# A change to a kernel

A Trainium2 kernel in raw Bass. Each change is traced through the code before it is run; then its result is given, and at the end why.

## The inputs

From the reference program:

~~~python
D_MODEL = 1024
BATCH = 1
SEQ = 2048
DEPTH = 1
CHUNK = 64
N_META = 16
N_MIXERS = 3
POOL_WINDOWS = (2, 4, 8, 16)
N_POOL_GROUPS = len(POOL_WINDOWS)
POOL_GROUP = D_MODEL // N_POOL_GROUPS
N_HEADS = 8
HEAD_DIM = D_MODEL // N_HEADS
KV_LATENT = D_MODEL // 4
IDX_HEADS = 8
IDX_DIM = 64
TOPK_MAX = 256
Q_BLOCK = 128
CONV_WIDTH = 3
D_FF = -(-8 * D_MODEL // (3 * 256)) * 256
B_PROJ = D_MODEL + KV_LATENT + IDX_HEADS * IDX_DIM + IDX_DIM + IDX_HEADS
ALPHA = (2.0 * DEPTH) ** 0.25
BETA = (8.0 * DEPTH) ** -0.25
LN_EPS = 1e-5
kernel_name = "hybrid_pool_dsa_shortconv_deepnorm_trunk"
_drawn_inputs = setup_inputs
def setup_inputs(seed: int = 0) -> dict:
    key = jax.random.key(seed)
    ks = iter(jax.random.split(key, 32))
    n_a, n_b, n_c = _n_of_kind(0), _n_of_kind(1), _n_of_kind(2)
    def nrm(shape, scale):
        return jax.random.normal(next(ks), shape, jnp.float32) * scale
    def near_one(shape):
        return 1.0 + nrm(shape, 0.02)
    d = D_MODEL
    return {
        "x": nrm((BATCH, SEQ, d), 1.0),
        "meta": nrm((N_META, d), 1.0),
        "a_w_in": nrm((n_a, d, d), d ** -0.5),
        "a_w_group": nrm((n_a, N_POOL_GROUPS, POOL_GROUP, POOL_GROUP), POOL_GROUP ** -0.5),
        "a_scale": near_one((n_a, d)),
        "a_w_out": nrm((n_a, d, d), BETA * d ** -0.5),
        "b_w_in": nrm((n_b, d, B_PROJ), d ** -0.5),
        "b_w_uk": nrm((n_b, N_HEADS, HEAD_DIM, KV_LATENT), HEAD_DIM ** -0.5),
        "b_w_uv": nrm((n_b, N_HEADS, KV_LATENT, HEAD_DIM), KV_LATENT ** -0.5),
        "b_w_out": nrm((n_b, d, d), BETA * d ** -0.5),
        "c_w_in": nrm((n_c, d, 3 * d), d ** -0.5),
        "c_conv": nrm((n_c, CONV_WIDTH, d), CONV_WIDTH ** -0.5),
        "c_w_out": nrm((n_c, d, d), BETA * d ** -0.5),
        "ln_mix_g": near_one((DEPTH, d)),
        "ln_mix_b": nrm((DEPTH, d), 0.02),
        "ffn_w_gu": nrm((DEPTH, d, 2 * D_FF), d ** -0.5),
        "ffn_w_down": nrm((DEPTH, D_FF, d), BETA * D_FF ** -0.5),
        "ln_ffn_g": near_one((DEPTH, d)),
        "ln_ffn_b": nrm((DEPTH, d), 0.02),
    }
def setup_inputs(seed=0):
    import zlib
    import numpy as np
    out = dict(_drawn_inputs(seed))
    spreads = {}
    factors = {'meta': 8.0, 'a_scale': 6.832, 'ln_mix_b': 2.743, 'ln_ffn_g': 2.882, 'ln_ffn_b': 2.903}
    for name, (base, spread) in spreads.items():
        noise = np.random.default_rng([zlib.crc32(name.encode()), seed]).standard_normal(out[name].shape)
        drawn = base * np.exp(spread * noise) if base else spread * noise
        out[name] = __import__('jax').numpy.asarray(drawn.astype(out[name].dtype))
    for name, factor in factors.items():
        out[name] = (out[name] * factor).astype(out[name].dtype)
    return out
~~~

## The kernel

This version passes the check below. Parts that the changes do not touch are left out, as marked.

~~~python
import functools
import math
from contextlib import ExitStack
import concourse.bass as bass
from concourse import mybir
F32 = mybir.dt.float32
F32R = mybir.dt.float32r
ALU = mybir.AluOpType
ACT = mybir.ActivationFunctionType
P = 128
TOK = 512
CW = 256
# ... lines 13 to 18 left out
H = max(WINDOWS)
KB = 1024
NP = 7
def trunk(nc, x, x_t, meta_t, w_in, first_t, second_t, w_group_t, w_out, mix_g, mix_b, w_gu, w_down, ffn_g, ffn_b,
          out, fold_dram, h_dram, hf_dram, af_dram, wt_dram, a22_dram, ft_dram):
    SEQ, D = x.shape
    N_META = meta_t.shape[2]
    JF = w_gu.shape[0]
    KT = D // P
    BLOCKS = SEQ // TOK
    TT = TOK // P
    PAIRS = D // CW
    HALVES = D // TOK
    KC = KT // 2
    MIXC = KT // KC
    CHUNK = KT * CW
    assert KT == 8 and PAIRS == GROUPS == TT == HALVES * MIXC and N_META == H and CHUNK == KC * TOK == 2 * D
# ... lines 36 to 45 left out
    def c_in(h, i):
        return MIX0 + h * HALF_CHUNKS + i
# ... lines 48 to 59 left out
    Q = 32
    QT = P // Q
    assert QT == 4 and D // QT == KT * Q
# ... lines 63 to 65 left out
    with ExitStack() as ctx:
        def sb(name, shape, dt=F32):
            return ctx.enter_context(nc.sbuf_tensor(name, shape, dt))
        def sem(name):
            return ctx.enter_context(nc.semaphore(name))
# ... lines 71 to 76 left out
        mov = [at(f"mov{n}", R0 + off * KB, [P, KT, 2, TOK], F32R) for n, off in enumerate((32, 0))]
        ring = [[at(f"ring{h}{n}", R0 + off * KB, [P, 2, KC, TOK], F32R) for n, off in enumerate(offs)]
                for h, offs in enumerate(((32, 48), (16, 0)))]
        group_t = at("group_t", R0, [P, GROUPS, 2, TOK], F32R)
        idle = at("idle", R0 + 16 * KB, [P, TOK], F32R)
        first = at("first", R0 + 18 * KB, [P, 3 * KT + 2 * TOK])
        second = at("second", R0 + 24 * KB, [P, 2 * TOK])
        fold_st = at("fold_st", R0 + 64 * KB, [P, GROUPS, 2, D])
        d11, d21, d12, e3, d22 = (at(f"d{n}", R0 + (64 + 8 * n) * KB, [P, KC, TOK]) for n in range(5))
# ... lines 86 to 93 left out
        hist = at("hist", G0 + 5 * KB, [P, KT, H])
        meta_sb = at("meta_sb", G0 + 6 * KB, [P, KT, N_META])
        meta_rows = at("meta_rows", G0 + 7 * KB, [P, CW])
        zm = [at(f"zm{n}", off, [P, TT, D]) for n, off in enumerate((Z0, N0))]
        gb = at("gb", GB0, [P, 2, D])
        meta_s = at("meta_s", N0, [P, KT, P], F32R)[:]
        st_mix = [at(f"st_mix{n}", R0 + off * KB, [P, 4, KC, P]) for n, off in enumerate((80, 88))]
        ss_mix = at("ss_mix", R0 + 96 * KB, [P, 4, KC, P])
        nat_gu = at("nat_gu", N0, [P, 2, QT, D // QT])
        st_gu = at("st_gu", Z0, [P, 4, KC, P])
        ss_gu = at("ss_gu", Z0 + 8 * KB, [P, 4, KC, P])
        FA_AT = (32, 48, 64, 80, 96, 0, 16)
        fa = [[at(f"fa{i}", R0 + FA_AT[i] * KB, [P, 2, TT, KC, P], F32R) for i in range(NP)]]
        fa.append([at("fb0", Z0, [P, 2, TT, KC, P], F32R)])
        fa[1] += [at(f"fb{i}", R0 + FA_AT[i - 1] * KB, [P, 2, TT, KC, P], F32R) for i in range(1, NP)]
        fs = [at(f"fs{n}", off, [P, TT, KC, P]) for n, off in enumerate((N0, V0, G0))]
        wf = at("wf", W0, [P, 8, 2, KC, P], F32R)
        wr = at("wr", X0, [P, 2, 4, KC * P])
        u2 = [at(f"u2{n}", off, [P, TOK]) for n, off in enumerate((X0 + 16 * KB, X0 + 18 * KB, X0 + 20 * KB, G0 + 8 * KB))]
        wt = at("wt", X0 + 16 * KB, [P, 3, KC * P])
# ... lines 114 to 118 left out
        dt_raw = [at(f"dt_raw{e}", off, [P, 4, TOK // 2]) for e, off in enumerate((GB0, V0))]
        dt_t = [at(f"dt_t{e}", off + 4 * KB, [P, 4, TOK // 2]) for e, off in enumerate((GB0, V0))]
# ... lines 121 to 131 left out
        ident = sb("ident", [P, P])
        parts = sb("parts", [P, N_META])
        mix_gb_sb = sb("mix_gb_sb", [P, 2 * KT])
# ... lines 135 to 142 left out
        acc = ctx.enter_context(nc.psum_tensor("acc", [P, 6, TOK], F32))
        turn = ctx.enter_context(nc.psum_tensor("turn", [P, 2, TOK], F32))
# ... lines 145 to 148 left out
        z_landed = [[sem(f"z_landed{e}{j}") for j in range(TT)] for e in range(2)]
# ... lines 150 to 154 left out
        rows_stored = [[sem(f"rows_stored{e}{j}") for j in range(TT)] for e in range(2)]
# ... lines 156 to 159 left out
        pair_landed = [sem("pair_landed0"), sem("pair_landed1")]
        st_stored = [sem("st_stored0"), sem("st_stored1")]
# ... lines 162 to 174 left out
        mix_gb_kept = sem("mix_gb_kept")
# ... lines 176 to 206 left out
        d_lo_ready = sem("d_lo_ready")
# ... lines 208 to 212 left out
        added = sem("added")
# ... lines 214 to 220 left out
        normed = sem("normed")
# ... lines 222 to 227 left out
        turn_done = sem("turn_done")
        turn_taken = sem("turn_taken")
        ss_made = sem("ss_made")
# ... lines 231 to 254 left out
        group_sb = zm[0][:, 0:2, :].rearrange("p a d -> p (a d)")
        scale_sb = first[:, 0:KT]
        mix_g_sb, mix_b_sb = (mix_gb_sb[:, n * KT:(n + 1) * KT] for n in range(2))
        FINE = 2
# ... lines 259 to 271 left out
        def group_raw(n):
            return (first[:, 3 * KT:3 * KT + TOK], second[:, TOK:], group_sb[:, GROUP_PIECE[n]])[n]
        def wout_raw(grp, e, cols):
            if grp == 0 and (e, cols.start) == (0, 0):
                return first[:, 3 * KT + TOK:]
# ... lines 277 to 279 left out
        def x_raw(b, i):
            return zm[0][:, i] if b == 0 and i >= 2 else nat[:, i % 2]
        def raw_of(c, slot):
            return raw_first[:] if c == c_in(0, 0) else raw[:, slot]
        def after_fold(c):
            return c - (GROUPS - 1)
        LAST = BLOCKS - 1
        LAST_HALF = LAST // 2
        MIX_END = c_mix(LAST_HALF, NP - 1) + 1
        def mov_of(b):
            return mov[b in (1, 2)]
# ... lines 291 to 297 left out
        A_BANK = (acc[:, 4, :], acc[:, 5, :], turn[:, 0, :], turn[:, 1, :])
# ... lines 299 to 304 left out
        def added_by(h, t, m):
            return h * HALF_ADDS + ADDED[t] + (2 if t == 3 else 1) * (m + 1)
# ... lines 307 to 311 left out
        def out_is_done(eng, h, t, m):
            if m < TT - 1:
                eng.wait_ge(out_done, (NP * h + t) * (TT - 1) + m + 1)
            else:
                eng.wait_ge(chunk_done, mix_done(h, t))
        def bank(n, which):
            return acc[:, 3 * (n % 2) + which, :]
# ... lines 319 to 331 stand in the diff
        def form_place(q):
            half, i = form_of(q)
            return fa[1][0] if q == NP else fa[half][i]
        FS_SLOT = (1, 2, 1, 2, 1, 2, 1, 0, 1, 0, 1, 0, 1, 0)
        def fs_uses(q):
            return FS_SLOT[:q].count(FS_SLOT[q])
        def fs_holder(q):
# ... lines 339 to 347 left out
        FORM_HI.update({(HALF_UNITS - 1, place): NP + q for place, q in ((1, 2), (3, 3), (5, 4), (6, 5))})
# ... lines 349 to 354 left out
        TF_STEP = [{n: v for v, n in enumerate(units)} for units in TF_UNITS]
# ... lines 356 to 364 left out
        def turned_in(n):
            step, at_ = (n - TURN0) // 3, (n - TURN0) % 3
            return (TT + step, 2 * at_) if n >= TURN0 and step < TT and at_ < 2 else (None, None)
# ... lines 368 to 372 left out
        def down_bank(k):
            return acc[:, k % 8, :] if k % 8 < 6 else turn[:, k % 8 - 6, :]
# ... lines 375 to 379 left out
        def _(sp):
            def load_chunk(c, slot, src):
                if c == c_in(0, 1):
                    sp.wait_ge(wout_lo_ready, wout_before(GROUPS))
                elif c > c_in(0, 1):
                    sp.wait_ge(w_lo_ready, after_fold(c - 2))
                for t in (2, 3, 5, 6):
                    if c == c_mix(0, t):
                        sp.wait_ge(ft_stored, 16 * KC)
                src = src.rearrange("p a b -> p (a b)")
                sp.dma_start(raw_of(c, slot)[:, 0:src.shape[1]], src).then_inc(raw_landed[slot], 16)
# ... lines 391 to 400 left out
            def load_x(b, i):
                if b == 1 and i < 2:
                    sp.wait_ge(x_lo_ready, i + 1)
                elif b:
# ... lines 405 to 408 left out
            def load_z(b, j):
                e = b % 2
                if b >= 2:
                    sp.wait_ge(rows_stored[e][j], 16)
                    sp.wait_ge(turn_done, TT * (j + 1))
                elif not e:
# ... lines 415 to 418 left out
                sp.dma_start(zm[e][:, j, :], x_rows[:, b * TT + j, :]).then_inc(z_landed[e][j], 16)
            def store_h(b, j):
                sp.wait_ge(normed, b * TT + (LAST_ROWS.index(j) if b == LAST else j) + 1)
                sp.dma_start(h_rows[:, b * TT + j, :], zm[b % 2][:, j, :]).then_inc(rows_stored[b % 2][j], 16)
# ... lines 423 to 432 left out
            def store_fold(grp):
                sp.wait_ge(fold_a_staged, grp + 1)
                sp.wait_ge(fold_b_staged, grp + 1)
                for ct in range(2):
                    k = 2 * ORDER.index(grp) + ct
                    dst = fold_dram.rearrange("(n c) p k t -> c k p n t", n=HALVES)[k // KC, k % KC]
                    src = fold_st[:, grp, ct, :].rearrange("p (n t) -> p n t", n=HALVES)
                    sp.dma_start(dst, src).then_inc(fold_stored[grp % 2], 16)
            def load_group2():
                sp.dma_start(group_sb[:, GROUP_PIECE[2]], w_group_t).then_inc(group2_landed, 16)
            def w_down_cols(w, step):
                half = slice(step % 2 * (TOK // 2), (step % 2 + 1) * (TOK // 2))
                return w[:, :, step // 2, half].rearrange("b p n -> p b n")
            def load_tform(e, v):
                if v:
                    sp.wait_ge(tf_made[e], 4 * v)
                elif e == 0:
                    for j in LAST_ROWS[0:2]:
                        sp.wait_ge(rows_stored[1][j], 2 * 16)
# ... lines 452 to 454 left out
            def store_tform(e, v):
                sp.wait_ge(tf_made[e], 4 * (v + 1))
                sp.dma_start(w_down_cols(wt_dram, e * TF_COUNT[0] + v), dt_t[e][:]).then_inc(tf_stored[e], 16)
            def load_pair(pi, a):
                half, j = pi // TT, pi % TT
                if pi == TT:
                    sp.wait_ge(fa_lo, NP)
# ... lines 462 to 472 stand in the diff
                    for n in range(2):
                        sp.wait_ge(st_stored[n], 16 * TT // 2 * (half + 1))
                    sp.wait_ge(ss_stored, 16 * TT * (half + 1))
                if FS_SLOT[q] == 1 and q >= NP:
                    sp.wait_ge(tf_stored[1], 16 * TF_COUNT[1])
                if fs_holder(q) is not None:
                    sp.wait_ge(fa_lo, fs_holder(q) + 1)
                elif q < 2:
# ... lines 481 to 490 left out
            def load_unit(n):
                if n == 0:
                    sp.wait_ge(w_lo_ready, after_fold(MIX_END - 2))
                elif n == 1:
# ... lines 495 to 510 left out
            def store_s(j):
                sp.wait_ge(s_made, 4 * j + 4)
                for t, src in ((3, sx[:, 0]), (5, sx[:, 1]), (2, sa[:, 0]), (4, sa[:, 1])):
                    sp.dma_start(af_dram[t, :, :, j, :].rearrange("m p t -> p m t"),
                                 src.rearrange("p h t -> p (h t)").rearrange("p (m t) -> p m t", t=P)
                                 ).then_inc(s_stored, 16)
            def load_dw(t, q):
# ... lines 518 to 524 left out
                if blk is None:
                    tforms_stored(sp)
                src = w_down[blk] if blk is not None else wt_dram[{2: 2, 3: 0, 5: 1, 6: 3}[t]]
                sp.dma_start(dwr[:, w % 2, 0:n, :], src[:, DP[q]:DP[q] + n, :]).then_inc(dwr_landed[w % 2], 16)
# ... lines 529 to 538 left out
            def load_mgb():
                sp.wait_ge(fa_lo, 2 * NP)
                for n, v in enumerate((mix_g, mix_b)):
# ... lines 542 to 564 left out
            sp.dma_start(first[:], first_t).then_inc(first_landed, 16)
# ... lines 566 to 573 left out
            load_chunk(c_in(0, 0), 0, w_in[0])
# ... lines 575 to 577 left out
            load_chunk(c_in(0, 1), 1, w_in[1])
            store_fold(1)
            def load_in(h, i):
                load_chunk(c_in(h, i), c_in(h, i) % 2, w_in[i])
            def load_mix(h, t):
                load_chunk(c_mix(h, t), c_mix(h, t) % 2, mix_weights(t))
# ... lines 584 to 590 left out
            load_in(0, 2)
            store_ft(0)
            load_ft(1)
            load_in(0, 3)
# ... lines 595 to 601 left out
            load_mix(0, 0)
            load_z(1, 0)
            load_z(1, 1)
            load_mix(0, 1)
            load_z(1, 2)
            load_z(1, 3)
            load_mix(0, 2)
            load_x(2, 0)
            load_x(2, 1)
            load_mix(0, 3)
            load_mix(0, 4)
            load_x(2, 2)
            load_mix(0, 5)
            load_x(2, 3)
            load_mix(0, 6)
            load_in(1, 0)
            load_x(3, 0)
            load_x(3, 1)
# ... lines 620 to 641 stand in the diff
            load_mix(1, 3)
            load_form(2)
            load_mix(1, 4)
            load_form(3)
            load_mix(1, 5)
            load_mix(1, 6)
            load_form(4)
# ... lines 649 to 654 left out
            for n in range(UNITS):
# ... lines 656 to 675 left out
                if turned_in(n + 1)[1] == 0:
                    load_pair(turned_in(n + 1)[0], 1)
                if turned_in(n)[1] == 0:
                    load_pair(turned_in(n)[0], 0)
# ... lines 680 to 708 left out
            for k in range(DSTEPS):
# ... lines 710 to 720 left out
                if k == MT:
                    sp.wait_ge(g_first_stored, 16)
                    sp.wait_ge(s_made, 4)
                    for q, v in enumerate((ffn_g, ffn_b)):
# ... lines 725 to 727 left out
                elif 3 <= k < 7:
# ... lines 729 to 746 left out
        def _(pool):
            def sub(out_, a, b):
                return nc.gpsimd.tensor_tensor(out_, a, b, ALU.subtract)
            def rstd_of(s):
                pool.wait_ge(var_ready, s + 1)
                if s:
                    pool.wait_ge(normed, s * TT)
# ... lines 754 to 781 left out
            def pair_sums(pi):
                st, ss = st_of(pi), ss_of(pi)
                if pi == 0:
                    pool.wait_ge(d_lo_ready, NP)
                pool.wait_ge(turn_taken, 2 * (4 * pi + 4))
# ... lines 787 to 789 left out
                nc.gpsimd.tensor_tensor(ss[:, 0], a21, a22, ALU.add).then_inc(ss_made, 1)
                sub(ss[:, 2], a11, a21).then_inc(ss_made, 1)
                pool.wait_ge(ss_made, 4 * pi + 1)
                sub(ss[:, 1], ss[:, 0], a11).then_inc(ss_made, 1)
                pool.wait_ge(ss_made, 4 * pi + 3)
                sub(ss[:, 3], a12, ss[:, 1]).then_inc(ss_made, 1)
                pool.wait_ge(ss_made, 4 * pi + 4)
# ... lines 797 to 832 left out
            nc.gpsimd.memset(ident[:], 0.0).then_inc(ident_zero, 1)
            pool.wait_ge(ident_zero, 1)
            nc.gpsimd.affine_select(out=ident[:], in_=ident[:], compare_op=ALU.not_equal, fill=1.0, base=0,
                                    pattern=[[-1, P]], channel_multiplier=1).then_inc(ident_ready, 1)
            pool.wait_ge(ident_ready, 1)
            nc.gpsimd.tensor_tensor(parts[:], ident[:, 0:N_META], ident[:, LO_AT:LO_AT + N_META], ALU.add).then_inc(ident_ready, 1)
# ... lines 839 to 842 left out
            for k in range(KC):
# ... lines 844 to 878 left out
                nc.gpsimd.tensor_tensor(zz, zz, hs[:, m % 2], ALU.add).then_inc(h2_added, 1)
            for r in range(2 * MT):
                pool.wait_ge(var_ready, BLOCKS + r + 1)
                nc.gpsimd.tensor_tensor(rstd[:, r:r + 1], var_eps[:, r:r + 1], minus_half[:, 0:1], ALU.pow
                                        ).then_inc(rstd_ready, 1)
        @block.tensor
        def _(pe):
# ... lines 886 to 901 stand in the diff
                    for k in range(KT):
                        if before is not None and m == 0:
                            before(k)
                        for n3, (a, v) in enumerate(PARTS):
                            mm = nc.tensor.matmul(acc[:, 2 * banks + m, :], w[:, a, k, m * P:(m + 1) * P],
                                                  x_of[:, k, v, :], start=k == 0 and n3 == 0,
# ... lines 908 to 915 stand in the diff
                pe.wait_ge(d_lo_ready, NP * h + t + 1)
                w = split[:, c % 2].rearrange("p s (k n) -> p s k n", n=TOK)
                for m in range(TT):
                    if t == 0 and h == 0 and m < 2:
# ... lines 920 to 926 stand in the diff
                        pe.wait_ge(added, added_by(h, 1, m))
                    elif t == 4:
                        pe.wait_ge(added, added_by(h, 3, m))
                    elif t == 6:
                        pe.wait_ge(added, added_by(h, 5, m))
                    bank_ = (A_BANK if t in (0, 1, 3, 4) else B_BANK)[m]
                    for k in range(KC):
                        for n3, (v, a) in enumerate(PARTS):
                            mm = nc.tensor.matmul(bank_, ring[h][t % 2][:, v, k, m * P:(m + 1) * P], w[:, a, k, :],
                                                  start=t in (0, 3) and k == 0 and n3 == 0,
                                                  stop=k == KC - 1 and n3 == 2, skip_group_check=True)
                    mm.then_inc(out_done if m < TT - 1 else chunk_done, 1)
            pe.wait_ge(idle_zero, 1)
            for _ in range(9):
                nc.tensor.matmul(turn[:, 1, :], idle[:, 0:P], idle[:], start=True, stop=True)
# ... lines 942 to 944 left out
            for grp in range(GROUPS):
                w = split[:, grp % 2].rearrange("p s (e n) -> p s e n", e=2)
                gt = group_t[:, grp].rearrange("p s (e c) -> p s e c", e=2)
                for ct in range(2):
# ... lines 949 to 951 left out
                    for e in range(2):
                        for n in range(HALVES):
                            part = wout_before(grp) + ((HALVES * e + n if grp < FINE else e) + 1)
                            for n3, (a, v) in enumerate(((0, 0), (1, 0), (0, 1))):
                                if ct == 0 and n3 == 0:
                                    pe.wait_ge(wout_hi_ready, part)
                                    pe.wait_ge(group_hi_ready, min(grp + 1, 3))
                                elif ct == 0 and n3 == 1:
                                    pe.wait_ge(group_lo_ready, min(grp + 1, 3))
                                elif ct == 0:
                                    pe.wait_ge(wout_lo_ready, part)
                                mm = nc.tensor.matmul(acc[:, 2 * (q % 3) + n, :], gt[:, a, e, ct * P:(ct + 1) * P],
                                                      w[:, v, e, n * TOK:(n + 1) * TOK],
                                                      start=e == 0 and n3 == 0, stop=e == 1 and n3 == 2)
                    mm.then_inc([fold_done, chunk_done][ct], 1)
            def meta_products(i):
                chunk_is_split(c_in(0, i))
# ... lines 969 to 972 left out
                for k in range(KT):
                    for a in range(2):
                        mm = nc.tensor.matmul(acc[:, 4, 0:CW], meta_s[:, k, :], w[:, a, k, :],
                                              start=k == 0 and a == 0, stop=k == KT - 1 and a == 1)
                mm.then_inc(meta_rows_done, 1)
            def meta_features(i):
# ... lines 979 to 983 left out
                for m in range(2):
                    mm = nc.tensor.matmul(acc[:, 5, m * H:(m + 1) * H], meta_rows[:, m * P:(m + 1) * P], parts[:],
                                          start=True, stop=True)
                mm.then_inc(meta_u_done, 1)
            def mixer_block(h):
                def x_is_split(k):
                    if k % 2 == 0:
                        pe.wait_ge(x_lo_ready, k // 2 + 1)
                for p, (e, i) in enumerate(STEPS):
                    b = 2 * h + e
                    first = h == 0 and e == 0
                    if p in (0, 2) and not (first and p == 0):
                        pe.wait_ge(x_lo_ready, b * PAIRS + PAIRS)
                    if first:
                        meta_products(i)
                    if p >= 2:
                        pe.wait_ge(u_staged, 2 * PAIRS * h + p - 1)
                    elif first:
# ... lines 1002 to 1012 stand in the diff
                mixer_block(h)
                for t in range(NP):
                    outward(h, t)
            def product(n, i):
                half = n // HALF_UNITS
                pe.wait_ge(wf_lo, NP * n + i + 1)
                if n == 0:
# ... lines 1020 to 1024 left out
                        pe.wait_ge(a22_landed, 16)
                if i == 0 and n >= 2:
                    if n % 2 == 0:
                        pe.wait_ge(gate_done, 4 * (n // 2 - 1) + 1)
                    else:
                        pe.wait_ge(up_done, 3 * (n // 2 - 1) + 1)
                elif i == 0:
# ... lines 1032 to 1038 stand in the diff
                    pe.wait_ge(b_seeded, n + 1)
                if i == 4:
                    pe.wait_ge(c_seeded, n + 1)
                if i == 6:
                    pe.wait_ge(c22_made, n + 1)
                dst = (bank(n, 0), bank_d, bank(n, 1), bank(n, 0), bank(n, 1), bank(n, 2), bank(n, 1))[i]
                slot = (NP * n + i) % 8
                for k in range(KC):
                    for n3, (a, v) in enumerate(PARTS):
                        mm = nc.tensor.matmul(dst, wf[:, slot, a, k, :], fa[half][i][:, v, :, k, :],
                                              start=i < 2 and k == 0 and n3 == 0, stop=k == KC - 1 and n3 == 2,
                                              skip_group_check=True)
                mm.then_inc(prod_done, 1)
# ... lines 1052 to 1054 left out
            for k in range(DSTEPS):
# ... lines 1056 to 1059 left out
                elif t == NP - 1:
                    pe.wait_ge(z_copied, MT + m + 1)
                elif t >= 2:
                    pe.wait_ge(taken, taken_by(t - 1, m))
                elif m == 3:
                    pe.wait_ge(up_done, 3 * 2 * JF)
                elif m == 0:
                    pe.wait_ge(gate_done, 4 * 2 * JF)
                elif m == 6:
                    pe.wait_ge(s5_taken, UNITS)
                for p in range(JF):
                    if m == 0:
                        pe.wait_ge(dw_lo, JF * t + p + 1)
                    slot = (JF * t + p) % 16
                    for n3, (v, a) in enumerate(PARTS):
                        mm = nc.tensor.matmul(down_bank(k), da[k % 3][:, v, p, :], dw[:, slot, a, :],
                                              start=t < NP - 1 and p == 0 and n3 == 0, stop=p == JF - 1 and n3 == 2,
                                         skip_group_check=True)
                    if m == MT - 1 and p < JF - 1:
                        mm.then_inc(dw_used, 1)
                mm.then_inc(down_done, 1)
        def dw_slot_free(eng, v):
            if v < 16:
                eng.wait_ge(prod_done, NP * UP_LAST + 2 + v // 4)
            elif (v - 16) % JF == JF - 1:
# ... lines 1085 to 1088 left out
        def _(act):
            def split_hi(c, slot, kn=CHUNK):
                act.wait_ge(raw_landed[slot], (c - slot) * 8 - 8 * (GROUPS - 2))
                act.wait_ge(chunk_done, used_up(c - 2))
                nc.scalar.copy(split[:, slot, 0, 0:kn], raw_of(c, slot)[:, 0:kn]).then_inc(w_hi_ready, 1)
            def x_hi(b, i):
                if b == 0 and i >= 2:
                    act.wait_ge(x_late_landed[i % 2], 16)
                else:
                    act.wait_ge(nat_landed[i % 2], 16 * (2 * b + i // 2 + 1) - (16 if b else 0))
                if i == 0 and b:
# ... lines 1100 to 1130 stand in the diff
                    store_turned(pi)
            def stage_u(b, i):
                act.wait_ge(chunk_done, in_done(b, i))
                if b or i:
                    act.wait_ge(d_ready, staged_by(b, i) - 1)
                nc.scalar.mul(staged(), pair(i % 2), 1.0 / WINDOWS[ORDER[i]]).then_inc(u_staged, 1)
            def d_hi(h, t):
# ... lines 1138 to 1155 left out
            def wout_hi(grp):
                for n, (e, cols) in enumerate(WOUT_PIECES[grp]):
                    if grp == 0 and n == 0:
                        act.wait_ge(first_landed, 16)
                    elif grp == 0:
# ... lines 1161 to 1184 left out
            split_hi(c_in(0, 0), 0)
# ... lines 1186 to 1189 left out
            split_hi(c_in(0, 1), 1)
# ... lines 1191 to 1196 left out
            def form_hi(q):
# ... lines 1198 to 1201 left out
                elif half and q > NP:
                    act.wait_ge(prod_done, NP * (HALF_UNITS - 1) + i)
                elif half:
                    for m in range(2):
                        act.wait_ge(st_stored[m], 16 * TT)
                    act.wait_ge(ss_stored, 16 * 2 * TT)
                elif i < 2:
                    act.wait_ge(chunk_done, in_done(LAST, PAIRS - 1))
                elif i == 2:
                    act.wait_ge(d_lo_ready, NP * LAST_HALF + 4)
                    act.wait_ge(sd_made, 7 * (LAST_HALF + 1))
                elif i < 5:
                    act.wait_ge(d_lo_ready, NP * LAST_HALF + (6 if i == 3 else NP))
                elif i == 5:
                    act.wait_ge(chunk_done, mix_done(LAST_HALF, NP - 2))
                else:
                    act.wait_ge(chunk_done, mix_done(LAST_HALF, NP - 1))
                nc.scalar.copy(form_place(q)[:, 0], fs[FS_SLOT[q]][:]).then_inc(fa_hi, 1)
            def unit_hi(n, i):
# ... lines 1221 to 1226 left out
                elif held < -4:
                    act.wait_ge(chunk_done, mix_done(LAST_HALF, NP - 2))
                else:
                    act.wait_ge(chunk_done, mix_done(LAST_HALF, NP - 1))
                nc.scalar.copy(wf[:, (NP * n + i) % 8, 0].rearrange("p k n -> p (k n)"), w_source(n, i)
                               ).then_inc(wf_hi, 1)
            def norm(s, j):
                act.wait_ge(shift_ready, s + 1)
                zz = zm[s % 2][:, j, :]
                nc.scalar.activation(zz, zz, ACT.Identity, bias=shift[:, j:j + 1],
                                     scale=rstd[:, j:j + 1]).then_inc(normed, 1)
            def mixer_block(h):
                for p, (e, i) in enumerate(STEPS):
                    b = 2 * h + e
                    c = c_in(h, 0) + {0: 1, 3: 2, 4: 3, 7: 4}.get(p, 0)
                    if c > c_in(h, 0) and c != c_in(0, 1):
                        split_hi(c, c % 2)
                    if p >= 1:
                        stage_u(2 * h + STEPS[p - 1][0], STEPS[p - 1][1])
# ... lines 1246 to 1264 stand in the diff
                    if c < MIX_END:
                        split_hi(c, c % 2)
                    if t == 0:
                        stage_u(2 * h + 1, PAIRS - 1)
                    if 1 <= t < NP - 1:
                        d_hi(h, t + 1)
                    if h == 0 and t in (0, 1, 2, 4):
# ... lines 1272 to 1285 left out
                    if t == NP - 1:
                        for j in range(TT if h == 0 else 2):
                            norm(2 * h, j)
# ... lines 1289 to 1295 left out
            def gate_out(jj, q, src):
# ... lines 1297 to 1300 left out
                elif q == 0 and jj:
# ... lines 1302 to 1305 left out
                nc.scalar.activation(g_of(jj)[:, q, :], src, ACT.Silu).then_inc(gate_done, 1)
# ... lines 1307 to 1316 left out
            def act_form_hi(k):
# ... lines 1318 to 1320 left out
                elif k == 2:
# ... lines 1322 to 1330 left out
            def new_form(n, place):
                if (n, place) in FORM_HI:
                    form_hi(FORM_HI[n, place])
            for n in range(UNITS):
# ... lines 1335 to 1342 left out
                if n == 0:
                    act.wait_ge(added, added_by(LAST_HALF, NP - 1, 1))
# ... lines 1345 to 1359 left out
                if n == 0:
                    norm(LAST - 1, 2)
                    norm(LAST - 1, 3)
                if n in (2, 3):
                    for j in LAST_ROWS[2 * (n - 2):2 * (n - 1)]:
                        norm(LAST, j)
# ... lines 1366 to 1368 left out
                if nxt:
# ... lines 1370 to 1373 left out
                    if turned_in(n)[1] == 2:
                        scale_turned(turned_in(n)[0], 0)
# ... lines 1376 to 1394 left out
                if turned_in(n)[1] == 2:
                    scale_turned(turned_in(n)[0], 1)
# ... lines 1397 to 1430 left out
        def _(dve):
            def split_lo(c, slot, kn=CHUNK):
                dve.wait_ge(w_hi_ready, after_fold(c))
                nc.vector.tensor_tensor(split[:, slot, 1, 0:kn], raw_of(c, slot)[:, 0:kn],
                                        f32(split[:, slot, 0, 0:kn]), ALU.subtract).then_inc(w_lo_ready, 1)
            def x_lo(b, i):
                dve.wait_ge(x_hi_ready, b * PAIRS + (i + 1))
                nc.vector.tensor_tensor(mov_of(b)[:, 2 * i:2 * i + 2, 1, :], x_raw(b, i).rearrange("p (k t) -> p k t", k=2),
                                        f32(mov_of(b)[:, 2 * i:2 * i + 2, 0, :]), ALU.subtract).then_inc(x_lo_ready, 1)
            LINKS = [1 + int(math.log2(w)) if w > 2 else 1 for w in (WINDOWS[g] for g in ORDER)]
            LINKS_BLOCK = sum(LINKS)
            def pool(b, i):
# ... lines 1443 to 1449 left out
                if b == 1 and i == 2:
                    dve.wait_ge(ft_made, 4 * KC)
                if b == 2 and i == 0:
                    dve.wait_ge(sd_made, 7)
                if b == 2 and i == 2:
                    dve.wait_ge(st_stored[0], 16 * TT // 2)
                    dve.wait_ge(ss_made, 4 * (TT - 1))
# ... lines 1457 to 1475 left out
            def d_sums(h, i):
                lo, hi = (slice(n * KC // 2, (n + 1) * KC // 2) for n in range(2))
                ks = (lo, hi)[i % 2]
                dve.wait_ge(d_ready, staged_by(2 * h + 1, i))
                if i == 0:
                    if h == 0:
                        dve.wait_ge(ft_stored, 16 * KC)
                    else:
                        dve.wait_ge(st_stored[1], 16 * TT // 2)
                        dve.wait_ge(ss_made, 4 * TT)
# ... lines 1486 to 1491 left out
                dve.wait_ge(d_lo_ready, NP * h + 1)
                nc.vector.tensor_tensor(d11[:, ks], d21[:, ks], d11[:, ks], ALU.subtract).then_inc(sd_made, 1)
            def d_s4(h):
                dve.wait_ge(sd_made, 7 * h + 6)
                dve.wait_ge(d_lo_ready, NP * h + 2)
                nc.vector.tensor_tensor(d12[:], d12[:], d11[:], ALU.subtract).then_inc(sd_made, 1)
            def d_lo(h, t):
                dve.wait_ge(d_hi_ready, NP * h + t + 1)
                nc.vector.tensor_tensor(ring[h][t % 2][:, 1], FORM_D[t][:], f32(ring[h][t % 2][:, 0]), ALU.subtract
                                        ).then_inc(d_lo_ready, 1)
            def row_half(h, t, m):
                e, cols = {1: (0, 0), 3: (1, 1), 4: (0, 1), 5: (1, 1), 6: (1, 0)}[t]
                return zm[e][:, m, cols * TOK:(cols + 1) * TOK]
            def add_rows(h, t, tiles=range(TT)):
                for m in tiles:
                    rows_ = row_half(h, t, m)
                    if t in (1, 3):
                        dve.wait_ge(z_landed[t // 3][m], 16 * (h + 1))
                    out_is_done(dve, h, t, m)
                    if t == 5:
                        dve.wait_ge(added, added_by(h, 3, m))
                        nc.vector.tensor_tensor(rows_, rows_, B_BANK[m], ALU.add).then_inc(added, 1)
                    else:
                        nc.vector.scalar_tensor_tensor(out=rows_, in0=rows_, scalar=ALPHA,
                                                       in1=(B_BANK if t == 6 else A_BANK)[m],
                                                       op0=ALU.mult, op1=ALU.add).then_inc(added, 1)
                    if t == 3:
                        dve.wait_ge(u2_copied, TT * h + m + 1)
                        nc.vector.tensor_tensor(A_BANK[m], u2[m][:], A_BANK[m], ALU.add).then_inc(added, 1)
            def rows_stats(h, t):
                e, cols = {1: (0, 0), 4: (0, 1), 5: (1, 1), 6: (1, 0)}[t]
                dve.wait_ge(added, added_by(h, t, TT - 1))
# ... lines 1524 to 1527 left out
            def aggregate(s):
                if s:
                    dve.wait_ge(normed, s * TT)
# ... lines 1531 to 1544 left out
            def wout_lo(grp):
                for n, (e, part) in enumerate(WOUT_PIECES[grp]):
                    dve.wait_ge(wout_hi_ready, wout_before(grp) + n + 1)
                    cols = slice(e * D + part.start, e * D + part.stop)
                    nc.vector.scalar_tensor_tensor(out=split[:, grp % 2, 1, cols], in0=wout_raw(grp, e, part),
# ... lines 1550 to 1563 left out
            nc.vector.tensor_copy(mix_gb_sb[:], first[:, KT:3 * KT]).then_inc(mix_gb_kept, 1)
# ... lines 1565 to 1573 left out
            split_lo(c_in(0, 0), 0)
# ... lines 1575 to 1578 left out
            split_lo(c_in(0, 1), 1)
# ... lines 1580 to 1583 left out
            def form_lo(q):
                dve.wait_ge(fa_hi, q + 1)
                nc.vector.tensor_tensor(form_place(q)[:, 1], fs[FS_SLOT[q]][:], f32(form_place(q)[:, 0]),
                                        ALU.subtract
                                        ).then_inc(fa_lo, 1)
            def unit_lo(n, i):
                dve.wait_ge(wf_hi, NP * n + i + 1)
# ... lines 1591 to 1596 stand in the diff
                    if c > c_in(h, 0) and c != c_in(0, 1):
                        split_lo(c, c % 2)
                    if p == 7:
                        d_sums(h, 0)
                        d_sums(h, 1)
                    if h and p == 0:
                        rows_stats(0, 6)
                        stats_are_done(1)
                        aggregate(1)
                    if p < 2:
                        x_lo(2 * h + 1, 2 * p)
                        x_lo(2 * h + 1, 2 * p + 1)
                    if h == 0 and p in (1, 2, 5, 6):
                        taken = (1, 2, 5, 6).index(p)
                        take_meta(taken)
                        dve.wait_ge(meta_u_taken, taken + 1)
# ... lines 1613 to 1620 stand in the diff
                for t in range(NP):
                    c = c_mix(h, t) + 1
                    if c < MIX_END:
                        split_lo(c, c % 2)
                    if t == 0:
                        d_lo(h, 1)
                        d_sums(h, 2)
# ... lines 1628 to 1656 left out
                    elif t in (1, 3, 4, 5) or h == 0 and t == 6:
# ... lines 1658 to 1664 left out
            def up_out(jj, q, src):
                dve.wait_ge(gate_done, 4 * jj + 4)
                nc.vector.tensor_tensor(g_of(jj)[:, q, :], g_of(jj)[:, q, :], src, ALU.mult).then_inc(up_done, 1)
# ... lines 1668 to 1682 left out
                nc.vector.tensor_tensor(dw[:, v % 16, 1, :], dwr[:, w % 2, v % JF % 2, :], f32(dw[:, v % 16, 0, :]),
                                        ALU.subtract).then_inc(dw_lo, 1)
            def new_form(n, place):
                if (n, place) in FORM_LO:
                    form_lo(FORM_LO[n, place])
            def turn_block(n, place):
                pi, step = turned_in(n)
# ... lines 1690 to 1701 stand in the diff
                if n and nxt:
                    unit_lo(n + 1, 0)
                    new_form(n, 0)
                if n and gate:
                    dve.wait_ge(prod_done, NP * n)
                    up_out(jj - 1, 1, bank(n - 1, 1))
                if turned_in(n)[1] == 2:
# ... lines 1709 to 1716 left out
                if n == 0:
                    dve.wait_ge(added, added_by(LAST_HALF, NP - 1, 2))
# ... lines 1719 to 1724 left out
                elif nxt:
# ... lines 1726 to 1741 left out
                if gate:
# ... lines 1743 to 1746 left out
                    elif jj > JF + 1:
                        dve.wait_ge(a_stored[2], 16 * (jj - JF - 1))
                    elif jj:
# ... lines 1750 to 1752 left out
                    dst = g_of(jj)[:, 3, :]
                else:
                    if jj:
                        dve.wait_ge(up22_done, jj)
                    dst = up22[:]
                nc.vector.tensor_tensor(dst, s5[:], bank(n, 1), ALU.add).then_inc(c22_made, 1)
                if n == 0:
                    for q in range(4):
                        unit_lo(1, q)
                    rows_stats(LAST_HALF, 5)
                    rows_stats(LAST_HALF, 6)
# ... lines 1764 to 1789 left out
            dve.wait_ge(normed, BLOCKS * TT)
            def take(k):
# ... lines 1792 to 1799 left out
                src, dst = ((None, None), (z0[:, m, 0], z0[:, m, 0]), (z1[:, m, 0], z1[:, m, 0]),
# ... lines 1801 to 1809 left out
                nc.vector.tensor_tensor(dst, src, down_bank(k), ALU.add).then_inc(taken, 1)
# ... lines 1811 to 1827 left out
            def center(r, zz):
                for dst, src, cols in (((zz, zz, slice(0, D)),) if r < MT else
                                       ((zz[:, 0, :], c21(r - MT), slice(0, TOK)),
                                        (zz[:, 1, :], zz[:, 1, :], slice(TOK, D)))):
                    if r < MT:
                        dst = src = zz.rearrange("p h t -> p (h t)")
                    nc.vector.scalar_tensor_tensor(out=dst, in0=src, scalar=mv[:, r, 0:1], in1=gb[:, 0, cols],
# ... lines 1835 to 1934 left out
~~~

## The check

Each version is built for the chip and then run in the instruction-level simulator with its race detector on. The run must end, and the outputs must be finite and agree with the reference within bounds. A version can fail by a data race, a semaphore race, a deadlock, NaN or inf, wrong values, a read of memory that it has not written, or a refusal by the build. The simulator fills memory that was never written with NaN and refuses most reads of bytes that still belong to an earlier tile.

## Change 1, to the kernel above

~~~diff
--- before.py
+++ after.py
@@ -319,13 +319,13 @@
         bank_d = turn[:, 0, :]
         def st_of(pi):
             return st_mix[pi % 2] if pi < 4 else st_gu
-        def pair_rows(pi, a, kk):
-            return zm[a][:, pi].rearrange("p (r c) -> p c r", c=KT)[:, kk]
+        def pair_place(pi, a):
+            return zm[a][:, pi].rearrange("p (g n) -> p g n", g=QT) if pi < TT else nat_gu[:, a]
         TURN_ORDER = (0, 3, 1, 2)
-        def turned_block(n):
+        def turned_block(pi, n):
             a, kh = ((1, 0), (0, 0), (0, 1), (1, 1))[n]
-            src = nat_gu[:, a].rearrange("p g (r c) -> p g c r", c=KT)[:, :, kh * KC:(kh + 1) * KC]
-            return st_gu[:, n].rearrange("p k (g t) -> p g k t", t=Q), src
+            src = pair_place(pi, a).rearrange("p g (r c) -> p g c r", c=KT)[:, :, kh * KC:(kh + 1) * KC]
+            return st_of(pi)[:, n].rearrange("p k (g t) -> p g k t", t=Q), src
         HF_OF = (0, 3, 4, 1, 5, 6, 2)
         def form_of(q):
             return (0, q) if q < NP else (1, (q - NP - 1) % NP)
@@ -462,11 +462,13 @@
                     for e in range(2):
                         for row in range(TT):
                             sp.wait_ge(rows_stored[e][row], 2 * 16)
-                else:
+                elif pi > TT:
                     sp.wait_ge(turn_done, TT * pi)
+                else:
+                    sp.wait_ge(rows_stored[a][pi], 16)
                 src = h_dram.rearrange("(h a j g t) (q c) -> h j a g q t c", h=2, a=2, j=TT, g=QT, q=QT)[half, j, a]
                 for n in range(QT):
-                    sp.dma_start(nat_gu[:, a, n], src[n]).then_inc(pair_landed[a], 16)
+                    sp.dma_start(pair_place(pi, a)[:, n], src[n]).then_inc(pair_landed[a], 16)
             def load_form(q):
                 half, i = form_of(q)
                 if q % NP == 0:
@@ -620,22 +622,30 @@
             load_in(1, 1)
             for j in range(TT):
                 store_h(0, j)
+            load_in(1, 2)
+            load_pair(0, 0)
+            load_pair(1, 0)
             load_x(3, 2)
             load_x(3, 3)
             for j in range(TT):
                 store_h(1, j)
-            load_in(1, 2)
+            load_pair(0, 1)
+            load_pair(1, 1)
+            load_pair(2, 0)
+            load_pair(2, 1)
+            load_in(1, 3)
+            load_pair(3, 0)
+            load_pair(3, 1)
             load_z(2, 0)
             load_z(3, 0)
-            load_in(1, 3)
             load_z(2, 1)
             load_z(3, 1)
+            load_mix(1, 0)
             load_z(2, 2)
             load_z(3, 2)
-            load_mix(1, 0)
+            load_mix(1, 1)
             load_z(2, 3)
             load_z(3, 3)
-            load_mix(1, 1)
             load_mix(1, 2)
             load_form(0)
             load_form(1)
@@ -886,16 +896,7 @@
             PARTS = ((0, 1), (0, 0), (1, 0))
             def chunk_is_split(c):
                 pe.wait_ge(w_lo_ready, after_fold(c))
-            def turn_part(pi, k):
-                part = TT * pi + k
-                if k == 0:
-                    pe.wait_ge(normed, TT + pi + 1)
-                if part >= 2:
-                    pe.wait_ge(turn_taken, 2 * (part - 1))
-                for n, (a, kk) in enumerate(((1, k), (0, k), (0, KC + k), (1, KC + k))):
-                    mm = nc.tensor.transpose(turn[:, k % 2, n * P:(n + 1) * P], pair_rows(pi, a, kk), ident[:])
-                mm.then_inc(turn_done, 1)
-            def hidden(c, x_of, slot, banks, before=None, between=None):
+            def hidden(c, x_of, slot, banks, before=None):
                 chunk_is_split(c)
                 w = split[:, slot].rearrange("p s (k n) -> p s k n", n=CW)
                 for m in range(2):
@@ -908,8 +909,6 @@
                                                   stop=k == KT - 1 and n3 == 2)
                     if m == 1:
                         mm.then_inc(chunk_done, 1)
-                    if between is not None:
-                        between(m)
             def outward(h, t):
                 c = c_mix(h, t)
                 chunk_is_split(c)
@@ -920,7 +919,6 @@
                         pe.wait_ge([meta_rows_staged, meta_u_taken][m], PAIRS)
                     elif t == 0 and h:
                         pe.wait_ge(added, added_by(h - 1, 4, m))
-                        pe.wait_ge(turn_taken, 2 * TT * TT)
                     elif t == 1:
                         pe.wait_ge(u2_seeded, TT * h + m + 1)
                     elif t == 3:
@@ -1002,11 +1000,7 @@
                         pe.wait_ge([fold_a_staged, fold_b_staged][i], GROUPS)
                     else:
                         pe.wait_ge(added, added_by(h - 1, 6, 2 * i + 1))
-                    def turn_two(m):
-                        turn_part(p - 1, 2 * m)
-                        turn_part(p - 1, 2 * m + 1)
-                    hidden(c_in(h, i), mov_of(b), c_in(h, i) % 2, p % 2, x_is_split if first and p == 0 else None,
-                           turn_two if h and 1 <= p <= TT else None)
+                    hidden(c_in(h, i), mov_of(b), c_in(h, i) % 2, p % 2, x_is_split if first and p == 0 else None)
                     if first:
                         meta_features(i)
             for h in range(2):
@@ -1032,7 +1026,7 @@
                     pe.wait_ge(added, added_by(LAST_HALF, 6, 0 if n == 0 else TT - 1))
                 if i == 1:
                     if n == 0:
-                        pe.wait_ge(turn_taken, 2 * TT * TT)
+                        pe.wait_ge(added, added_by(LAST_HALF, 4, 2))
                     else:
                         pe.wait_ge(s5_taken, n)
                 if i == 2:
@@ -1100,31 +1094,16 @@
                     act.wait_ge(chunk_done, (GROUPS, in_done(1, PAIRS - 1), mix_done(0, NP - 1))[b - 1])
                 nc.scalar.copy(mov_of(b)[:, 2 * i:2 * i + 2, 0, :], x_raw(b, i).rearrange("p (k t) -> p k t", k=2)
                                ).then_inc(x_hi_ready, 1)
-            def take_turn(pi, k):
-                part = TT * pi + k
-                act.wait_ge(turn_done, part + 1)
-                if k == 0 and pi < 2:
-                    act.wait_ge(d_lo_ready, NP)
-                if k == 0 and pi >= 2:
-                    act.wait_ge(st_stored[pi % 2], 16 * (pi // 2))
-                    act.wait_ge(ss_made, 4 * (pi - 1))
-                if part == 0:
-                    act.wait_ge(mix_gb_kept, 1)
-                for n, kk in enumerate((k, KC + k)):
-                    nc.scalar.activation(st_of(pi)[:, 2 * n:2 * n + 2, k, :],
-                                         turn[:, k % 2, 2 * n * P:2 * (n + 1) * P].rearrange("p (b t) -> p b t", t=P),
-                                         ACT.Identity, bias=mix_b_sb[:, kk:kk + 1], scale=mix_g_sb[:, kk:kk + 1]
-                                         ).then_inc(turn_taken, 1)
-                if k == KC - 1:
-                    store_turned(pi)
             def store_turned(pi):
                 act.wait_ge(turn_taken, 2 * TT * (pi + 1))
                 nc.scalar.dma_start(pair_forms(pi)[:, 0:3, :], st_of(pi)[:, 1:4].rearrange("p f k t -> p f (k t)")
                                     ).then_inc(st_stored[pi % 2], 16)
             def scale_turned(pi, kh):
                 act.wait_ge(turn_done, TT * pi + 3 + kh)
+                if pi == 0:
+                    act.wait_ge(mix_gb_kept, 1)
                 for k in range(KC):
-                    both, kk = st_gu[:, 2 * kh:2 * kh + 2, k, :], kh * KC + k
+                    both, kk = st_of(pi)[:, 2 * kh:2 * kh + 2, k, :], kh * KC + k
                     nc.scalar.activation(both, both, ACT.Identity, bias=mix_b_sb[:, kk:kk + 1],
                                          scale=mix_g_sb[:, kk:kk + 1]).then_inc(turn_taken, 1)
                 if kh:
@@ -1246,19 +1225,16 @@
                     if b == 0:
                         stage_meta(i)
                     if h and 2 <= p <= TT + 1:
-                        take_turn(p - 2, 2)
-                        take_turn(p - 2, 3)
-                    if h and 1 <= p <= TT:
-                        take_turn(p - 1, 0)
-                        take_turn(p - 1, 1)
+                        scale_turned(p - 2, 0)
+                        scale_turned(p - 2, 1)
                     if p >= 6:
                         d_hi(h, p - 6)
                     if p < 2:
                         x_hi(2 * h + 1, 2 * p)
                         x_hi(2 * h + 1, 2 * p + 1)
-                    if h and p < 2:
-                        norm(1, 2 * p)
-                        norm(1, 2 * p + 1)
+                    if h and p == 0:
+                        for j in range(TT):
+                            norm(1, j)
             def mixer_products(h):
                 for t in range(NP):
                     c = c_mix(h, t) + 1
@@ -1591,6 +1567,17 @@
                 s = (NP * n + i) % 8
                 nc.vector.tensor_tensor(wf[:, s, 1].rearrange("p k n -> p (k n)"), w_source(n, i),
                                         f32(wf[:, s, 0]).rearrange("p k n -> p (k n)"), ALU.subtract).then_inc(wf_lo, 1)
+            def turn_pair(pi):
+                if pi < 2:
+                    dve.wait_ge(d_lo_ready, NP)
+                else:
+                    dve.wait_ge(st_stored[pi % 2], 16 * (pi // 2))
+                    dve.wait_ge(ss_made, 4 * (pi - 1))
+                for step, n in enumerate(TURN_ORDER):
+                    if step % 2 == 0:
+                        dve.wait_ge(pair_landed[1 - step // 2], 16 * QT * (pi + 1))
+                    dst, src = turned_block(pi, n)
+                    nc.vector.transpose(dst, src).then_inc(turn_done, 1)
             def mixer_block(h):
                 for p, (e, i) in enumerate(STEPS):
                     c = c_in(h, 0) + {0: 1, 3: 2, 4: 3, 7: 4}.get(p, 0)
@@ -1613,8 +1600,12 @@
                     if h == 0 and p == 1:
                         for n in range(2):
                             dve.wait_ge(fold_stored[n], 16 * GROUPS)
+                    if h and p in (4, 5):
+                        turn_pair(p - 2)
                     if p >= 1:
                         pool(2 * h + STEPS[p - 1][0], STEPS[p - 1][1])
+                    if h and p in (1, 2):
+                        turn_pair(p - 1)
                     if p == 6:
                         d_lo(h, 0)
             def mixer_products(h):
@@ -1690,12 +1681,12 @@
                 if pi is None:
                     return
                 if step + place == 0:
-                    dve.wait_ge(pair_landed[1], 16 * QT * (pi - TT + 1))
+                    dve.wait_ge(pair_landed[1], 16 * QT * (pi + 1))
                     dve.wait_ge(st_stored[(pi - 1) % 2], 16 * ((pi + 1) // 2))
                     dve.wait_ge(ss_made, 4 * pi)
                 elif step + place == 2:
-                    dve.wait_ge(pair_landed[0], 16 * QT * (pi - TT + 1))
-                dst, src = turned_block(TURN_ORDER[step + place])
+                    dve.wait_ge(pair_landed[0], 16 * QT * (pi + 1))
+                dst, src = turned_block(pi, TURN_ORDER[step + place])
                 nc.vector.transpose(dst, src).then_inc(turn_done, 1)
             for n in range(UNITS):
                 jj, gate, nxt = n // 2, n % 2 == 0, n + 1 < UNITS
~~~

### Trace

1. The diff, in order.
   - `pair_place` and `turned_block(pi, n)` put pairs 0..3 in `zm[a][:, pi]`. Later pairs stay in `nat_gu`.
   - `load_pair` gives pairs 0..3 a wait on `rows_stored[a][pi]`. All pairs increment `pair_landed[a]`.
   - The SP order gains eight `load_pair` calls, and chunk and z loads move among them.
   - PE loses `turn_part`, the `between` hook and two `turn_taken` waits. `product` gains a wait on `added`.
   - ACT drops `take_turn` and uses `scale_turned` on `st_mix`. The four `norm(1, j)` move to p == 0.
   - DVE gains `turn_pair` at p = 1, 2, 4, 5 of half 1. `turn_block` now waits on `pi + 1`.

2. Place and source of an early pair. The source at `[half, j, a]` with half 0 is row tile a * 4 + pi. That is what `store_h(a, pi)` writes from `zm[a][:, pi]`. Could the load overtake that store, or overwrite bytes it still reads? `sp.wait_ge(rows_stored[a][pi], 16)` waits for the store's full 16, so both the DRAM bytes and the slot are free. The store itself waits on `normed`, so ACT's write is ordered too.

3. Shapes. `zm[a][:, pi]` has 1024 columns, which is g = 4 by n = 256, and `(r c)` with c = 8 gives r = 32. This matches `nat_gu` `[P, 2, 4, 256]`. The output `st_of(pi)[:, n]` is `[P, 4, 128]` split as (g t) with t = 32, and `st_mix` has the same shape as `st_gu`. The new Vector transposes are SBUF to SBUF in 32x32 blocks, the same form as the late ones.

4. Counts of `turn_done`. `turn_pair` gives 4 per pair, as `turn_part` did. `scale_turned` kh = 0 waits for 4 * pi + 3. The order 0, 3, 1, 2 has by then written blocks 0 and 1. kh = 1 waits for 4 * pi + 4, so all four are there. `turn_taken` rises by KC = 4 per kh, or 8 per pair. That equals `2 * TT * (pi + 1)` in `store_turned` and `2 * (4 * pi + 4)` in `pair_sums`.

5. Reuse of `st_mix`. Pair 2 waits for `st_stored[0]` 16 and `ss_made` 4, pair 3 for `st_stored[1]` 16 and `ss_made` 8. `pair_sums(pi)` makes 4 per pair, so the old reader is finished. Pairs 0 and 1 wait for `d_lo_ready` NP, which covers the half 0 forms at d12 and e3. That access is closed.

6. Reuse of `zm` by z loads. `load_z(2, j)` and `load_z(3, j)` wait for `turn_done` 4 * (j + 1), so pair j has been read out of both slots. Can they start before the pair load lands? The turn must itself wait for landing, so this rests on the landing wait in step 8.

7. Deadlock. SP issues `load_in(1, 2)` first; it needs c_in(1, 0) split, done in `mixer_products(0)`.
   - `load_x(3, 2)` follows pair loads that only need stores of block 0. `store_h(1, j)` needs the four norms, which ACT does at p = 0 after `x_hi(3, 0)` and `x_hi(3, 1)`. DVE does `aggregate(1)` at p = 0 before its `x_lo`.
   - At p = 1 DVE takes `x_lo(3, 2)` and `x_lo(3, 3)`, then `pool`, then `turn_pair(0)`. Its loads (0, 1) come after the stores of block 1, which need nothing later on DVE.
   - `load_in(1, 3)` needs c_in(1, 1) split (p = 0) and stands before the pair 3 loads. DVE needs it at p = 4.
   - `turn_pair(2)` at p = 4 needs pair 0 stored, which ACT does at p = 2. `load_z(2, 2)` needs `turn_done` 12, but `load_mix(1, 0)` stands before it.
   - `pool(2, 2)`, which waits for `st_stored[0]` 32 and `ss_made` 12, would follow pair 2's turn at p = 4 if `STEPS` (left out) has the order the chunk splits suggest. No cycle shows.

8. The landing semaphore. `turn_pair(0)` at step 0 waits for `pair_landed[1]` at 16 * 4 * 1 = 64, and at step 2 for `pair_landed[0]` at 64. Which DMAs can meet 64? SP issues `load_pair(0, 0)` and `load_pair(1, 0)` back to back, four DMAs each, all `.then_inc(pair_landed[0], 16)`. The second call waits only for `rows_stored[0][1]`, a store that has nothing to do with the first load's landing. So up to 128 can be coming on one semaphore with a wait at 64.

9. The same for a = 1. `load_pair(0, 1)`, `load_pair(1, 1)`, `load_pair(2, 1)` wait for `rows_stored[1][0..2]`. Then (3, 1) follows after `load_in(1, 3)`, whose wait is for a split made at p = 0. Does any line hold (1, 1) until (0, 1) has landed? None of `rows_stored`, `w_lo_ready` or the issue order does. DVE's first wait at 64 can be met by, say, three DMAs of pair 0 and one of pair 1, or by parts of each.

10. Is issue order on SP enough? The Trainium skill's DMA page says completion is not FIFO per issuing engine, and that two DMAs in flight sharing one semaphore let a wait pass before the earlier has landed. It asks for one semaphore per slot in flight. The kernel elsewhere keeps to this: `z_landed[e][j]`, `rows_stored[e][j]`, `raw_landed[slot]`. The full-count waits, such as `fold_stored[n]` at 64 = 2 groups * 2 * 16, are safe because nothing more increments them.

11. Did the old code have the same weakness? There each load of pair pi > 4 waited for `turn_done` at `TT * pi`, so pair pi - 1 had been turned and its landing counted before new increments were issued. The new early branch has no such line. Only the wait at 256 for pair 3 on each semaphore is full, since pair 4's load comes later behind `fa_lo`.

12. Consequence for data. DVE's transpose may read `zm[1][:, 0]` while pair 0's DMA still writes it. The bytes would be old normalised rows, so this is a data race as well, caused by the ambiguous wait.

13. Late pairs. `16 * QT * (pi + 1)` for pi = 4 is 320, which is 256 from the early pairs plus 64. `load_pair(4)` waits for `fa_lo` NP, far after the early turns. These counts fit.

14. Removed PE waits. The outward wait for `turn_taken` guarded `turn` against transposes, which are gone. A_BANK reuse at t == 0 keeps `added_by(h - 1, 4, m)`. `bank_d` is `turn[:, 0, :]` = A_BANK[2], whose last read is the add of t = 4, m = 2, and the new wait names exactly that. `mix_gb_kept` is kept in `scale_turned` for pi == 0.

15. Weighing. Shapes, slot reuse, banks and progress close. What does not close is `pair_landed[a]`: waits at 64, 128 and 192 with unordered increments from several pairs outstanding. The detector should meet it at the first `turn_pair(0)` wait, as a wait that different increments can meet; the data race on `zm` is its shadow. The forecast is a semaphore race.

Verdict before the run: it fails with a semaphore race (chance of passing: 6 in 100).

### Result

The version failed with a semaphore race.

~~~text
SemaphoreRace: DVE (I-13131) waits for semaphore $139 pair_landed1 >= 64, which can be met by SP (I-288) (incremented it to 16), SP (I-289) (incremented it to 32), SP (I-290) (incremented it to 48), SP (I-291) (incremented it to 64) and also by SP (I-303) (incremented it to 144), SP (I-304) (incremented it to 160), SP (I-305) (incremented it to 176), SP (I-306) (incremented it to 192): on hardware the wait may pass after either.
~~~

## Trying a fix

Step 9 found it: `pair_landed1 >= 64` counts pair 0's DMAs (I-288 to I-291), while I-303 to I-306, bringing 144 to 192, are pair 2's. A repair must order each early load after the previous pair's landing, for both `a`; `load_pair`'s early branch serves all eight.

~~~diff
--- before.py
+++ after.py
@@ -467,4 +467,6 @@
                 else:
                     sp.wait_ge(rows_stored[a][pi], 16)
+                    if pi:
+                        sp.wait_ge(pair_landed[a], 16 * QT * pi)
                 src = h_dram.rearrange("(h a j g t) (q c) -> h j a g q t c", h=2, a=2, j=TT, g=QT, q=QT)[half, j, a]
                 for n in range(QT):
~~~

Pairs 1, 2 and 3 are issued only after 64, 128 and 192 on their own semaphore, so increments not counted by a DVE wait follow those it counted. SP waits only for DMAs it already issued, so no new cycle of engines arises. Counts stay as they were. The remaining risk is a fault the first race hid, such as an order resting on left-out lines of `STEPS` or `pair_sums`; the printed slot and count checks close, so passing is likely. Chance of passing: 85 in 100.

The patched version passed the check.

The simulator run confirms that the two added lines remove the race and that nothing behind it fails; the patched version was not run on a chip. It is a cure: the early loads and the Vector turns both stay. It gives up overlap: early loads with one `a` no longer overlap, and later entries in SP's order wait behind the landings of pairs 0 to 2. The try's "must" is too strict: a semaphore for each early pair and each `a` would also remove the race, without that hold.

## Why change 1 failed

The rule that decides the case: an increment that a wait did not count is safe when it is ordered after the wait, or after the increments that the wait counted.

Before the change, early pairs did not use `pair_landed`, and `sp.wait_ge(turn_done, TT * pi)` held the loads of each late pair after the first until the pair before it was turned.

On a chip, the transpose could read `zm[1][:, 0]` before pair 0 lands, so the harm is real, though not run.

The trace in hindsight. The forecast was right, by the right cause. Steps 8 to 10 decided it. Step 8 undercounts: "up to 128 can be coming on one semaphore" takes two pairs only. `load_pair(2, 0)` and `load_pair(3, 0)` were held by no landing either, so up to 256 could be issued before the first turn. In the patched version the wait behind step 12's race counts pair 0's four DMAs alone. Step 7 rested on the left-out `STEPS`; the patched version keeps that order of loads and turns and ran to the end in the simulator.

To carry over. When several DMA loads are issued ahead on one semaphore, check every partial-count wait on it: the increments that it does not count must be ordered after that wait or after the increments that it counts, or go to a semaphore of their own.
